# A change to a kernel

A Trainium2 kernel in Tile. Each change is traced through the code before it is run; then its result is given, and at the end why.

## The inputs

From the reference program:

~~~python
D_MODEL = 1024
BATCH = 1
SEQ = 256
DEPTH = 1
D_MIX = D_MODEL
D_A = D_MIX // 2
D_B = D_MIX - D_A
HEAD_CH = 64
N_HEADS_A = D_A // HEAD_CH
N_HEADS_B = D_B // HEAD_CH
CONV_A_WIDTH = 3
CONV_B_WIDTH = 31
D_IN = 3 * D_A + 2 * D_B
N_GROUPS = 4
EXPERTS_PER_GROUP = 8
N_EXPERTS = N_GROUPS * EXPERTS_PER_GROUP
TOP_K_IN_GROUP = 2
D_EXPERT = D_MODEL // 2
EPS = 1e-6
DEPTH_2 = 2
GRID_W = 64
Q_BLOCK = 128
ROPE_THETA = 10000.0
GQA_HEADS = 8
GQA_KV_HEADS = 2
GQA_GROUP = GQA_HEADS // GQA_KV_HEADS
GQA_HEAD_DIM = 64
GQA_WIDTH = GQA_HEADS * GQA_HEAD_DIM
GQA_KV_WIDTH = GQA_KV_HEADS * GQA_HEAD_DIM
MLA_HEADS = 8
MLA_Q_RANK = 256
MLA_KV_RANK = 128
MLA_NOPE_DIM = 64
MLA_ROPE_DIM = 32
MLA_V_DIM = 64
MLA_QK_DIM = MLA_NOPE_DIM + MLA_ROPE_DIM
MLA_WIDTH = MLA_HEADS * MLA_V_DIM
MIX_WIDTH = GQA_WIDTH + MLA_WIDTH
IN_SIZES = (GQA_WIDTH, GQA_KV_WIDTH, GQA_KV_WIDTH, MLA_Q_RANK, MLA_KV_RANK + MLA_ROPE_DIM)
IN_WIDTH = sum(IN_SIZES)
MEM_TOKENS = 256
MEM_HEADS = 4
def setup_inputs(seed=0):
    out = dict(first_inputs(seed))
    for name, value in second_inputs(seed + 1).items():
        if name != "x":
            out[name + "_2"] = value
    return out
def setup_inputs(seed=0):
    import zlib
    import numpy as np
    out = dict(_drawn_inputs(seed))
    spreads = {}
    factors = {'beta_a': 3.158,
     'norm_ffn_g': 2.953,
     'b_route_group': 8.0,
     'b_route_expert': 3.645,
     'gqa_q_norm_2': 6.07,
     'gqa_k_norm_2': 6.473,
     'mla_q_norm_2': 5.341,
     'mla_kv_norm_2': 3.224,
     'out_norm_gqa_2': 3.647,
     'out_norm_mla_2': 3.206,
     'ln_mem_2': 8.0,
     'ln_mem_kv_2': 8.0,
     'ln_ffn_2': 4.186,
     'ln_final_2': 2.788}
    for name, (base, spread) in spreads.items():
        noise = np.random.default_rng([zlib.crc32(name.encode()), seed]).standard_normal(out[name].shape)
        drawn = base * np.exp(spread * noise) if base else spread * noise
        out[name] = __import__('jax').numpy.asarray(drawn.astype(out[name].dtype))
    for name, factor in factors.items():
        out[name] = (out[name] * factor).astype(out[name].dtype)
    return out
~~~

## The kernel

This version passes the check below. Parts that the changes do not touch are left out, as marked.

~~~python
from contextlib import ExitStack
import numpy as np
import concourse.bass as bass
import concourse.tile as tile
from concourse import mybir
from concourse._compat import with_exitstack
F32 = mybir.dt.float32
F32R = mybir.dt.float32r
BF16 = mybir.dt.bfloat16
I32 = mybir.dt.int32
AF = mybir.ActivationFunctionType
OP = mybir.AluOpType
AX = mybir.AxisListType
PSUM = bass.MemoryType.PSUM
T = 256
D = 1024
EPS = 1e-6
E1, G1, S1 = 32, 2, 64
E2, G2, S2 = 16, 4, 32
CAP2 = 32
GQA_ORDER = [0, 4, 1, 5, 2, 6, 3, 7]
NBUF = 24
FLAT = 2048
N_GP = 26
PLAIN = (0, 8, 9)
PV_COLS = [("norm_mix", 8), ("conv_a", 12), ("conv_b", 124), ("conv_bias", 4), ("ln_g", 4), ("ln_b", 4),
           ("beta", 8), ("norm_ffn", 8), ("norm_final", 8), ("ln_final", 8), ("route_bias", 36)]
for _l in range(2):
    PV_COLS += [(f"ln_mix{_l}", 8), (f"onorm{_l}", 8), (f"mla_q{_l}", 2), (f"mla_kv{_l}", 1), (f"ln_mem{_l}", 8),
                (f"ln_mem_kv{_l}", 8), (f"ln_ffn{_l}", 8), (f"gq{_l}", 128), (f"gk{_l}", 128)]
C_COLS = [("ident", 128), ("tri", 128), ("iota", 64), ("hind", 2), ("w4", 4), ("cosg", 128), ("sing", 128),
          ("cosm", 64), ("sinm", 64)]
def _offsets(cols):
    out, at = {}, 0
    for name, width in cols:
        out[name] = (at, width)
        at += width
    return out, at
PV_AT, PV_N = _offsets(PV_COLS)
C_AT, C_N = _offsets(C_COLS)
class WeightStream:
    def __init__(self, nc, pool, nbuf):
        self.nc, self.pool, self.nbuf = nc, pool, nbuf
        self.src, self.tiles = [], []
        self.used = self.freed = 0
        self.spare, self.count = [], 0
    def add(self, aps):
        self.src += aps
    def pump(self):
        while len(self.tiles) < len(self.src) and len(self.tiles) - self.freed < self.nbuf:
            ap = self.src[len(self.tiles)]
            t = self.pool.tile([128, FLAT], F32, tag="w", name=f"w{len(self.tiles)}")
            if ap is not None:
                self.nc.sync.dma_start(t[:, :ap.shape[1]], ap)
            self.tiles.append(t)
    def take(self, n):
        r = self.tiles[self.used:self.used + n]
        assert len(r) == n
        self.used += n
        return r
    def low(self):
        return self.spare.pop(0) if self.spare else self.again()
    def again(self):
        self.count += 1
        return self.pool.tile([128, FLAT], F32, tag="w", name=f"again{self.count}")
    def done(self, n):
        self.freed += n
        self.pump()
class Pieces:
    def __init__(self, buf, width):
        self.at = [buf[:, i:i + width] for i in range(0, buf.shape[1], width)]
        self.i = -1
    def __add__(self, other):
        self.at += other.at
        return self
    def next(self):
        self.i += 1
        return self.at[self.i % len(self.at)]
@with_exitstack
def kernel_body(ctx: ExitStack, tc: tile.TileContext, x, mem, pv, cst, wr1, wr2, win, wout,
                           w1, w3, w2, mx, memkv, wg, wu, wd, out, stop=None):
    nc = tc.nc
    V, A, PE, GP = nc.vector, nc.scalar, nc.tensor, nc.gpsimd
    ctx.enter_context(tc.manual_schedule())
    per = ctx.enter_context(tc.tile_pool(name="per", bufs=1))
    ring = ctx.enter_context(tc.tile_pool(name="ring", bufs=NBUF))
    sm = ctx.enter_context(tc.tile_pool(name="sm", bufs=2))
    psum = ctx.enter_context(tc.tile_pool(name="psum", bufs=8, space=PSUM))
    def bank(shape, name):
        return psum.tile(shape, F32, tag="ps", name=name)
    ws = WeightStream(nc, ring, NBUF)
    ws.add([None] * 12 + [win[i] for i in range(7)] + [None] + [win[7], wout[0], win[8], win[9]]
           + [wout[i] for i in range(1, 4)])
    def moe_chunks(G, wa, wb, wc, g):
        es = range(g * G, g * G + G)
        return [w[e, h] for w in (wa, wb, wc) for h in range(2) for e in es]
    OVER_AT, MEM_AT = E1 // G1 - 2, 8
# ... lines 98 to 106 left out
    for l in range(2):
        m = [mx[l, i, :, :w] for i, w in enumerate(MX_WIDTHS)]
        ws.add([None] * 9 + m[0:5] + [None] * 3 + m[5:7] + [None] * 4 + m[7:13] + [None] * 3 + m[13:15] + [None] * 2)
        for g in range(E2 // G2):
            if l == 0 and g == E2 // G2 - 1:
                ws.add([None] * 3)
            ws.add(moe_chunks(G2, wg[l], wu[l], wd[l], g))
            if l == 0 and g == 0:
                ws.add([mem, None, None] + [memkv[1, i] for i in range(4)])
    x_sb = per.tile([128, 2, D], F32, name="x_sb")
    c_sb = per.tile([128, C_N], F32, name="c_sb")
    pv_sb = per.tile([128, PV_N], F32, name="pv_sb")
# ... lines 119 to 122 left out
    wr1_sb = per.tile([128, 8, 36], F32, name="wr1_sb")
    wr2_sb = per.tile([128, 2, 8, 16], F32, name="wr2_sb")
# ... lines 125 to 127 left out
    half = per.tile([128, 16], F32, name="half")
    V.memset(half, -0.5)
    ones = per.tile([128, 128], F32, name="ones")
    V.memset(ones, 1.0)
    raw = [per.tile([128, D // 2], F32, name=f"raw{i}") for i in range(2)]
    junk_a, junk_v = (t.bitcast(BF16) for t in raw)
    def P(name):
        at, w = PV_AT[name]
        return pv_sb[:, at:at + w]
    def C(name):
        at, w = C_AT[name]
        return c_sb[:, at:at + w]
    ident = C("ident")
    def tsl(tt):
        return slice(tt * 128, (tt + 1) * 128)
    def mm(o, l, r, start, stop):
        PE.matmul(o, lhsT=l, rhs=r, start=start, stop=stop, skip_group_check=True)
    def mm3(o, x, w, start, stop):
        mm(o, x[0], w[0], start, False)
        mm(o, x[0], w[1], False, False)
        mm(o, x[1], w[0], False, stop)
    def split_high(src, high, copy=A.copy):
        copy(high.bitcast(F32R), src)
    def split_low(src, high, eng):
        low = ws.low()[:, :src.shape[1]]
        eng.tensor_tensor(low.bitcast(F32R), src, high, op=OP.subtract)
        return low
    def parts(*t):
        return [a.bitcast(F32R) for a in t]
    def chunk_parts(low, high, pattern, **kw):
        return [a.rearrange(pattern, **kw) for a in parts(high, low)]
    def split_chunk(src, high, eng, pattern, copy=A.copy, **kw):
        split_high(src, high, copy)
        return chunk_parts(split_low(src, high, eng), high, pattern, **kw)
    def bc(ap, n):
        return ap.unsqueeze(len(ap.shape)).to_broadcast(list(ap.shape) + [n])
    def power(r):
        GP.tensor_tensor(r, r, half[:, :r.shape[1]], op=OP.pow)
    def rsqrt(o, a):
        h = sm.tile(a.shape, F32, name="rs_h")
        t = sm.tile(a.shape, F32, name="rs_t")
        V.tensor_scalar(o.bitcast(I32), a.bitcast(I32), -0.5, float(0x5F3759DF), op0=OP.mult, op1=OP.add)
        V.tensor_scalar(h, a, -0.5, None, op0=OP.mult)
        for _ in range(3):
            V.tensor_tensor(t, o, o, op=OP.mult)
            V.tensor_tensor(t, t, h, op=OP.mult)
            V.scalar_tensor_tensor(o, t, 1.5, o, op0=OP.add, op1=OP.mult)
    def stats(src, name="r"):
        ss = sm.tile([128, 2], F32, name="ss")
        A.activation(junk_a, src[:, 0, :], AF.Square, accum_out=ss[:, 0:1])
        V.scalar_tensor_tensor(junk_v, src[:, 1, :], 1.0, src[:, 1, :], op0=OP.mult, op1=OP.mult,
                               accum_out=ss[:, 1:2])
        r = sm.tile([128, 2], F32, name=name)
        V.tensor_scalar(r, ss, 1.0 / D, EPS, op0=OP.mult, op1=OP.add)
        power(r)
        return r
# ... lines 184 to 199 left out
    def transposed(src, gain, dst):
        for tt in range(2):
            for b in range(2):
                transpose_bank(src, tt, b, gain, dst, b == 1)
    def split_scaled(src, g, low, high):
        A.activation(high.bitcast(F32R), src, AF.Copy, scale=g)
        V.scalar_tensor_tensor(low.bitcast(F32R), src, g, high, op0=OP.mult, op1=OP.subtract)
    def split_half(b, low, high):
        for tt in range(2):
            at = (slice(None), slice(4 * b, 4 * b + 4), tsl(tt))
            t = raw[tt].rearrange("p (k t) -> p k t", k=4)
            A.copy(high[at].bitcast(F32R), t)
            V.tensor_tensor(low[at].bitcast(F32R), t, high[at], op=OP.subtract)
    def transposed_half(src, gain, b, low, high):
        for tt in range(2):
            transpose_bank(src, tt, b, gain, None, False)
        split_half(b, low, high)
    def squares_half(ss, h):
        sl = slice(h * 512, h * 512 + 512)
        for tt in range(2):
            A.activation(junk_a[:, 0:512], x_sb[:, tt, sl], AF.Square, accum_out=ss[:, tt, h:h + 1])
    def mean_power(ss, name):
        r = sm.tile([128, 2], F32, name=name)
        V.tensor_tensor(r, ss[:, :, 0], ss[:, :, 1], op=OP.add)
        V.tensor_scalar(r, r, 1.0 / D, EPS, op0=OP.mult, op1=OP.add)
        power(r)
        return r
    def add_residual(ps, tt, h, scale=None):
        xs = x_sb[:, tt, h * 512:(h + 1) * 512]
        if scale is None:
            V.tensor_tensor(xs, ps, xs, op=OP.add)
        else:
            V.scalar_tensor_tensor(xs, ps, scale, xs, op0=OP.mult, op1=OP.add)
    def mixer1():
        with tc.tile_pool(name="m1", bufs=1) as wk:
            xn = ws.take(1)[0].rearrange("p (t d) -> p t d", t=2)
            h32, hT_h, hT_l, us, prods, abuf = ws.take(6)
            h32, hT_h, hT_l = (t.rearrange("p (k t) -> p k t", k=8) for t in (h32, hT_h, hT_l))
            hR = parts(hT_h, hT_l)
            high = ws.take(4)
            ws.spare = ws.take(1)
# ... lines 241 to 245 left out
            ss = sm.tile([128, 2], F32, name="ss")
            r = sm.tile([128, 2], F32, name="r")
            u_pad = wk.tile([128, 4, T + 30], F32, name="u_pad")
            GP.memset(u_pad[:, :, 0:15], 0.0)
            GP.memset(u_pad[:, :, T + 15:T + 30], 0.0)
            p_pad = wk.tile([128, 2, T + 2], F32, name="p_pad")
# ... lines 252 to 262 left out
            transposed(xn, P("norm_mix"), h32)
            ws.done(1)
            wcur = {}
            def split_win(c, eng):
                wcur[c] = split_chunk(ws.take(1)[0], high[c % 4], eng, "p (b k c) -> p b k c", b=2, k=8)
            def split_h():
                for b in range(2):
                    for tt in range(2):
                        at = (slice(None), slice(4 * b, 4 * b + 4), tsl(tt))
                        A.copy(hT_h[at].bitcast(F32R), h32[at])
                        V.tensor_tensor(hT_l[at].bitcast(F32R), h32[at], hT_h[at], op=OP.subtract)
            def block(j):
                c = j // 2
                p = bank([128, T], "proj")
                for k in range(8):
                    if c in PLAIN:
                        mm(p, wcur[c][:, j % 2, k, :], h32[:, k, :], k == 0, k == 7)
                    else:
                        mm3(p, [t[:, j % 2, k, :] for t in wcur[c]], [t[:, k, :] for t in hR], k == 0, k == 7)
                if j % 2:
                    ws.done(1)
                return p
            def tap(i, j):
                return P("conv_b")[:, i * 31 + j:i * 31 + j + 1]
            def conv_vector(i, taps, o):
                acc = [o, accs.next()]
                for n, j in enumerate(taps):
                    src = u_pad[:, i, j:j + T]
                    if n < 2:
                        A.activation(acc[n], src, AF.Identity, scale=tap(i, j),
                                     bias=0.0 if n else P("conv_bias")[:, i:i + 1])
                    else:
                        V.scalar_tensor_tensor(acc[n % 2], src, tap(i, j), acc[n % 2], op0=OP.mult, op1=OP.add)
                    yield
                V.tensor_tensor(acc[0], acc[0], acc[1], op=OP.add)
            def conv_scalar(i, taps, o):
                acc = [o, raw[1][:, T:2 * T]]
                for n, j in enumerate(taps):
                    src = u_pad[:, i, j:j + T]
                    if n < 2:
                        A.activation(acc[n], src, AF.Copy, scale=tap(i, j))
                    else:
                        t = prods.next()
                        A.activation(t, src, AF.Copy, scale=tap(i, j))
                        GP.tensor_tensor(acc[n % 2], acc[n % 2], t, op=OP.add)
                    yield
                GP.tensor_tensor(acc[0], acc[0], acc[1], op=OP.add)
            def steps(gen, n=1000):
                for _ in range(n):
                    if next(gen, "end") == "end":
                        return
            def b_products(i):
                pg = block(2 * i)
                sg = abuf[6 + i % 2]
                A.activation(sg, pg, AF.Sigmoid)
                pu = block(2 * i + 1)
                return i, pu, sg
            def b_gate(i, pu, sg):
                V.tensor_tensor(u_pad[:, i, 15:15 + T], pu, sg, op=OP.mult)
            va = {}
            def a_block(i, n):
                p = block(8 + 3 * i + n)
                t = abuf[3 * (i % 2) + n]
                A.copy(t, p)
                va[i, n] = t
            def a_conv(i):
                w = P("conv_a")
                c0 = va[i, 0]
                V.tensor_tensor(p_pad[:, i % 2, 1:1 + T], va[i, 1], c0, op=OP.mult)
                V.tensor_scalar(c0, p_pad[:, i % 2, 0:T], w[:, 3 * i:3 * i + 1], None, op0=OP.mult)
                for j in range(1, 3):
                    V.scalar_tensor_tensor(c0, p_pad[:, i % 2, j:j + T], w[:, 3 * i + j:3 * i + j + 1], c0,
                                           op0=OP.mult, op1=OP.add)
                V.tensor_tensor(y[:, 0, i, :], va[i, 2], c0, op=OP.mult)
            def a_square(i):
                A.activation(sqA[:, i, :], y[:, 0, i, :], AF.Square)
            rv = sm.tile([128, 2], F32, name="rv")
            def ln_mean():
                pm = bank([128, T], "mean")
                for i in range(4):
                    mm(pm, ones, u[:, i, :], i == 0, i == 3)
                for i in range(4):
                    V.scalar_tensor_tensor(u[:, i, :], pm, -1.0 / 512, u[:, i, :], op0=OP.mult, op1=OP.add)
                    A.activation(sq[:, i, :], u[:, i, :], AF.Square)
            def ln_var():
                p = bank([128, 2], "var")
                for tt in range(2):
                    for i in range(4):
                        mm(p[:, tt:tt + 1], sq[:, i, tsl(tt)], ones[:, 0:1], i == 0, i == 3)
                V.tensor_scalar(rv, p, 1.0 / 512, EPS, op0=OP.mult, op1=OP.add)
                power(rv)
            def ln_apply():
                p = bank([128, T], "rvb")
                for tt in range(2):
                    mm(p[:, tsl(tt)], rv[:, tt:tt + 1].to_broadcast([128, 128]), ident, True, True)
                for i in range(4):
                    V.tensor_tensor(u[:, i, :], u[:, i, :], p, op=OP.mult)
                    A.activation(y[:, 1, i, :], u[:, i, :], AF.Silu, scale=P("ln_g")[:, i:i + 1],
                                 bias=P("ln_b")[:, i:i + 1])
                    A.activation(sq[:, i, :], y[:, 1, i, :], AF.Square)
            def head_stats(part, b):
                ph = bank([128, 2, 4], "hst")
                for ii in range(2):
                    for tt in range(2):
                        mm(ph[:, tt, 2 * ii:2 * ii + 2], (sq if part else sqA)[:, 2 * b + ii, tsl(tt)], C("hind"),
                           True, True)
                rh = sm.tile([128, 8], F32, name="rh")
                V.tensor_scalar(rh, ph.rearrange("p a b -> p (a b)"), EPS, None, op0=OP.add)
                power(rh)
                return rh.rearrange("p (t h) -> p t h", t=2)
            def head_apply(part, b, rh):
                pb = bank([128, 2, T], "rhb")
                for ii in range(2):
                    for tt in range(2):
                        for n in range(2):
                            mm(pb[n * 64:n * 64 + 64, ii, tsl(tt)],
                               rh[:, tt, 2 * ii + n:2 * ii + n + 1].to_broadcast([128, 64]), ident, True, True)
                ts = [accs.next() for _ in range(2)]
                for ii in range(2):
                    i = 2 * b + ii
                    V.scalar_tensor_tensor(ts[ii], y[:, part, i, :], P("beta")[:, 4 * part + i:4 * part + i + 1],
                                           pb[:, ii, :], op0=OP.mult, op1=OP.mult)
                    A.copy(yn[0][:, part, i, :].bitcast(F32R), ts[ii])
                for ii in range(2):
                    at = (slice(None), part, 2 * b + ii)
                    V.tensor_tensor(yn[1][at].bitcast(F32R), ts[ii], yn[0][at], op=OP.subtract)
            y = yn = yR = None
            wo = []
            def split_wout(eng):
                i = len(wo)
                wo.append(split_chunk(ws.take(1)[0], high[i + 2], eng, "p (b n) -> p b n", b=2))
            def out_part(part, b, tt, h):
                for ii in range(2):
                    mm3(po[tt][h], [t[:, part, 2 * b + ii, tsl(tt)] for t in yR],
                        [t[:, ii, h * 512:(h + 1) * 512] for t in wo[2 * part + b]],
                        part == 0 and b == 0 and ii == 0, part == 1 and b == 1 and ii == 1)
            def plain_win(c):
                wcur[c] = ws.take(1)[0].rearrange("p (b k c) -> p b k c", b=2, k=8)
# ... lines 401 to 407 left out
            c0 = conv_vector(0, range(31), u[:, 0, :])
            steps(c0, 2)
            split_win(4, GP)
            steps(c0, 11)
            g1 = b_products(1)
            split_win(5, GP)
            b_gate(*g1)
            steps(c0, 12)
            g2 = b_products(2)
            split_win(6, GP)
            b_gate(*g2)
            steps(c0)
            c1 = conv_vector(1, range(31), u[:, 1, :])
            steps(c1, 6)
            g3 = b_products(3)
            y = ws.take(1)[0].rearrange("p (a i t) -> p a i t", a=2, i=4)
            split_win(7, GP)
            b_gate(*g3)
            part = raw[1][:, 0:T]
            cut = 31 - N_GP
            c3 = conv_scalar(3, range(cut, 31), part)
            steps(c3, 6)
            steps(c1)
            a_block(0, 0)
            a_block(0, 1)
            a_block(0, 2)
            a_conv(0)
            c2 = conv_vector(2, range(31), u[:, 2, :])
            steps(c2, 6)
            a_block(1, 0)
            steps(c3, 4)
            a_block(1, 1)
            steps(c3, 4)
            a_block(1, 2)
            a_conv(1)
            steps(c2)
            steps(c3, 4)
            a_block(2, 0)
            steps(c3, 4)
            a_block(2, 1)
            for i in range(2):
                a_square(i)
            split_wout(GP)
            steps(c3)
            plain_win(8)
            a_block(2, 2)
            rh = head_stats(0, 0)
            a_conv(2)
            a_square(2)
            a_block(3, 0)
            if cut:
                c3 = conv_vector(3, range(cut), u[:, 3, :])
                steps(c3)
                V.tensor_tensor(u[:, 3, :], u[:, 3, :], part, op=OP.add)
            plain_win(9)
            split_wout(GP)
            a_block(3, 1)
            a_block(3, 2)
            a_conv(3)
            a_square(3)
            yn = [ws.again().rearrange("p (a i t) -> p a i t", a=2, i=4) for _ in range(2)]
            yR = parts(*yn)
            ws.done(2)
            ln_mean()
            late = ws.take(2)
            split_high(late[0], high[0])
            head_apply(0, 0, rh)
            ln_var()
            rh = head_stats(0, 1)
            po = [[bank([128, 512], "wo") for _ in range(2)] for _ in range(2)]
            def late_low(i):
                wo.append(chunk_parts(split_low(late[i], high[i], V), high[i], "p (b n) -> p b n", b=2))
            for h in range(2):
                out_part(0, 0, 0, h)
            late_low(0)
            ln_apply()
            out_part(0, 0, 1, 0)
            head_apply(0, 1, rh)
            split_high(late[1], high[1])
            out_part(0, 0, 1, 1)
            rh = [head_stats(1, 0)]
            late_low(1)
            out_part(0, 1, 0, 0)
            rh.append(head_stats(1, 1))
            for tt, h in ((0, 1), (1, 0)):
                out_part(0, 1, tt, h)
            head_apply(1, 0, rh[0])
            out_part(0, 1, 1, 1)
            head_apply(1, 1, rh[1])
            for h in range(2):
                for tt in range(2):
                    out_part(1, 0, tt, h)
            lg = Logits(router_weights(P("norm_ffn"), wr1_sb, 36))
            for h in range(2):
                for tt in range(2):
                    out_part(1, 1, tt, h)
                    add_residual(po[tt][h], tt, h)
                    if h and tt == 0:
                        lg.transpose(0)
                lg.squares(h)
            ws.done(14)
            lg.begin()
            lg.products(0)
            lg.transpose(1)
            lg.products(1)
            ws.done(1)
            return lg
    def moe(G, S, E, gain, r, posm1, cw, hooks, nxt=None):
        ng = E // G
        with tc.tile_pool(name="moe", bufs=1) as wk:
# ... lines 518 to 523 left out
            def gather(j):
                es = slice(j * G, (j + 1) * G)
                oh, xo = (t[:, 0:256].rearrange("p (t g s) -> p t g s", t=2, g=G) for t in raw)
                ow = wk.tile([128, 2, G, S], F32, name="ow")
# ... lines 528 to 540 left out
            def up(xg):
                p = bank([128, 512], "up")
                for hf in range(2):
                    w = [c.rearrange("p (k f) -> p k f", k=4) for c in ws.take(G)]
                    for kk in range(4):
                        k = 4 * hf + kk
                        for s in range(G):
                            mm(p[s * S:(s + 1) * S, :], xg[:, k, s * S:(s + 1) * S], w[s][:, kk, :], k == 0, k == 7)
                    ws.done(G)
                return p
            def combine(j, c, yt, h):
                for tt in range(2):
                    mm(acc[tt][h], c[:, tsl(tt)], yt[:, h, :], j == 0, j == ng - 1)
            ow = gather(0)
            prev = None
            for j in range(ng):
                if nxt and j + 1 == ng:
                    nxt.begin()
                pg = up(xg)
                A.activation(si, pg, AF.Silu)
                pu = up(xg)
                V.tensor_tensor(si, si, pu, op=OP.mult)
                if prev is not None:
                    for h in range(2):
                        combine(*prev, h)
# ... lines 566 to 568 left out
                c = wk.tile([128, 256], F32, name="c")
# ... lines 570 to 576 left out
                yt = wk.tile([128, 2, 512], F32, name="yt")
                ws_d = [c_.rearrange("p (f n) -> p f n", f=4) for c_ in ws.take(2 * G)]
                last = j + 1 == ng
                for h in range(2):
                    pd = bank([128, 512], "dn")
                    w = ws_d[h * G:(h + 1) * G]
                    early = last and h and nxt and G == 4
                    for ss in (range(G // 2), range(G // 2, G)) if early else (range(G),):
                        for f in range(4):
                            for s in ss:
                                mm(pd[s * S:(s + 1) * S, :], at[:, f, s * S:(s + 1) * S], w[s][:, f, :], f == 0,
                                   f == 3)
                        if early and ss[0] == 0:
                            nxt.first_half()
                    ws.done(G)
                    if last and h and nxt:
                        nxt.weights()
                    if h and not (last and nxt):
                        A.copy(yt[:, h, :], pd)
                    else:
                        V.tensor_copy(yt[:, h, :], pd)
                    if last:
                        if h and nxt and not early:
                            nxt.first_half()
                        combine(j, c, yt, h)
                        for tt in range(2):
                            add_residual(acc[tt][h], tt, h)
                if last:
                    ws.done(1)
                    if nxt:
                        nxt.second_half()
# ... lines 608 to 610 left out
    def router_weights(gain, w_sb, n):
        GP.tensor_tensor(w_sb, w_sb, bc(gain, n), op=OP.mult)
        return w_sb
    class Logits:
        def __init__(self, wgt):
            self.wgt, self.n = wgt, wgt.shape[2]
            self.xT = ws.take(1)[0].rearrange("p (k t) -> p k t", k=8)
            self.ss = sm.tile([128, 2, 2], F32, name="ss_rt")
        def begin(self):
            self.pl = [bank([128, self.n], "lg") for _ in range(2)]
        def squares(self, h):
            squares_half(self.ss, h)
        def transpose(self, h):
            for tt in range(2):
                transpose_bank(x_sb, tt, h, None, self.xT, tt == 1)
        def products(self, h):
            for tt in range(2):
                for k in range(4 * h, 4 * h + 4):
                    mm(self.pl[tt], self.xT[:, k, tsl(tt)], self.wgt[:, k, :], k == 0, k == 7)
        def scale(self):
            return mean_power(self.ss, "r_rt")
    def positions(M, posm1, E):
        p = bank([128, 2, E], "pos")
        mm(p[:, 0, :], C("tri"), M[:, 0, :], True, True)
        mm(p[:, 1, :], ones, M[:, 0, :], True, False)
        mm(p[:, 1, :], C("tri"), M[:, 1, :], False, True)
        V.tensor_tensor(posm1, p, M, op=OP.mult)
    def route1(posm1, cw, lg):
        with tc.tile_pool(name="r1", bufs=1) as wk:
            pl, r = lg.pl, lg.scale()
            L = wk.tile([128, 2, 36], F32, name="L")
# ... lines 642 to 644 left out
            mg = wk.tile([128, 2], F32, name="mg")
            V.tensor_reduce(mg, L[:, :, 0:4], axis=AX.X, op=OP.max)
            eq = wk.tile([128, 2, 4], F32, name="eq")
# ... lines 648 to 650 left out
            first = wk.tile([128, 2], F32, name="first")
            V.tensor_reduce(first, eq, axis=AX.X, op=OP.max)
            pen = wk.tile([128, 2, 4], F32, name="pen")
            for tt in range(2):
                V.tensor_scalar(pen[:, tt, :], eq[:, tt, :], first[:, tt:tt + 1], -1e30, op0=OP.is_lt, op1=OP.mult)
            Lm = wk.tile([128, 2, 40], F32, name="Lm")
# ... lines 657 to 660 left out
            top = wk.tile([128, 2, 8], F32, name="top")
            t2 = wk.tile([128, 2, 8], F32, name="t2")
            GP.memset(t2, -3e38)
            Z = wk.tile([128, 2, 40], F32, name="Z")
# ... lines 665 to 669 left out
            M = wk.tile([128, 2, 32], F32, name="M")
            V.tensor_scalar(M, Z[:, :, 0:32], 3e38, None, op0=OP.is_equal)
            sub = wk.tile([128, 2, 36], F32, name="sub")
# ... lines 673 to 678 left out
            sg = wk.tile([128, 2], F32, name="sg")
            V.tensor_reduce(sg, sub[:, :, 0:4], axis=AX.X, op=OP.add)
            se = wk.tile([128, 2], F32, name="se")
# ... lines 682 to 686 left out
    def route2(posm1, cw, lg):
        with tc.tile_pool(name="r2", bufs=1) as wk:
            pl, r = lg.pl, lg.scale()
            nb = wk.tile([128, 2], F32, name="nb")
# ... lines 691 to 693 left out
            aff = wk.tile([128, 2, 16], F32, name="aff")
            se = wk.tile([128, 2], F32, name="se")
# ... lines 696 to 703 left out
            affT = wk.tile([16, T], F32, name="affT_sb")
            V.tensor_copy(affT, pt)
            m8 = wk.tile([16, 8], F32, name="m8")
# ... lines 707 to 709 left out
            sel = wk.tile([16, T], F32, name="sel")
            V.tensor_scalar(sel, affT, 0.0, None, op0=OP.is_lt)
            pos = wk.tile([16, T], F32, name="pos")
# ... lines 713 to 720 left out
    memory = {}
    def memory_kv(l):
        def run():
# ... lines 724 to 731 left out
            transposed(m_sb, P(f"ln_mem_kv{l}"), mT)
            ws.done(1)
            w = [c.rearrange("p (b k c) -> p b k c", b=2, k=8) for c in ws.take(2)]
            for h in range(4):
# ... lines 736 to 738 left out
                A.copy(kT[:, h, :], p)
            ws.done(2)
            w = [c.rearrange("p (k n) -> p k n", k=4) for c in ws.take(2)]
            for tt in range(2):
# ... lines 743 to 745 left out
                V.tensor_copy(v_mem[:, tt, :], p)
            ws.done(3)
            memory.update(kT=kT, v=v_mem)
        return run
    def overflow(posm1, cw, r):
        def run():
            with tc.tile_pool(name="ov", bufs=1) as wk:
# ... lines 753 to 757 left out
                cv = wk.tile([128, 2, 1], F32, name="cv")
                cov = wk.tile([128, 2, E1], F32, name="cov")
                V.tensor_scalar(cov, posm1, float(S1), None, op0=OP.is_gt)
                flag = wk.tile([128, 1], F32, name="flag")
# ... lines 762 to 765 left out
                fi = wk.tile([1, 1], I32, name="fi")
                V.tensor_copy(fi, pb[0][0:1, 0:1])
                some = nc.values_load(fi[0:1, 0:1], min_val=0, max_val=128)
                with tc.If(some > 0):
                    for tt in range(2):
                        A.activation(xr[:, tt, :], x_sb[:, tt, :], AF.Copy, scale=r[:, tt:tt + 1])
                    with tc.For_i(0, E1, 1) as e:
                        V.tensor_copy(cv, cov[:, :, bass.ds(e, 1)])
                        for tt in range(2):
# ... lines 775 to 782 left out
                            for wx, p in ((w1, pb[2]), (w3, pb[3])):
                                for hf in range(2):
                                    nc.sync.dma_start(wt, wx[bass.ds(e, 1), hf].rearrange("a p f -> p (a f)"))
                                    for kk in range(4):
                                        k = 4 * hf + kk
                                        mm(p, hT[:, k, :], wt[:, kk * 512:(kk + 1) * 512], k == 0, k == 7)
                                sg.append(p)
                            A.activation(act, sg[0], AF.Silu)
                            V.scalar_tensor_tensor(act, act, cv[:, tt, :], sg[1], op0=OP.mult, op1=OP.mult)
# ... lines 792 to 796 left out
                            for h in range(2):
# ... lines 798 to 800 left out
                                add_residual(pd[h], tt, h)
                ws.done(3)
        return run
    class Start2:
        def __init__(self, l):
            self.l = l
        def begin(self):
            l = self.l
            self.hT = [t.rearrange("p (k t) -> p k t", k=8) for t in ws.take(2)]
            self.hR = parts(self.hT[1], self.hT[0])
            self.tb = ws.take(1)[0]
            self.gain = P(f"ln_mix{l}")
            self.ss = [sm.tile([128, 2, 2], F32, name=f"ssm{i}") for i in range(2 - l)]
            if l == 0:
                self.gain = sm.tile([128, 8], F32, name="gg")
# ... lines 816 to 821 left out
            for n, key in (("k", "gk"), ("q", "gq")):
                gv = P(f"{key}{l}").rearrange("p (a c) -> p a c", a=2)
                cg = sm.tile([128, 2, 64], F32, name=f"cg{n}", bufs=1)
                sg = sm.tile([128, 2, 64], F32, name=f"sg{n}", bufs=1)
# ... lines 826 to 828 left out
        def weights(self):
            self.bufs = ws.take(3) + [self.tb]
            self.high = ws.take(5)
            ws.spare = ws.take(1)
            self.kv = ws.take(1)[0]
            split_high(self.kv, self.high[0])
        def first_half(self):
            transposed_half(x_sb, self.gain, 0, *self.hT)
        def gained(self, b):
            squares_half(self.ss[0], b)
            if self.l == 0:
                cols = slice(b * 512, (b + 1) * 512)
                for tt in range(2):
                    GP.tensor_tensor(x_sb[:, tt, cols], x_sb[:, tt, cols], self.tb[:, cols], op=OP.mult)
        def second_half(self):
            q = ws.take(2)
            high = self.high
            split_high(q[0], high[1])
            self.gained(0)
            self.wkv = chunk_parts(split_low(self.kv, high[0], V), high[0], "p (k n) -> p k n", k=8)
# ... lines 849 to 851 left out
            for tt in range(2):
                transpose_bank(x_sb, tt, 1, self.gain, None, False)
            split_high(q[1], high[2])
            split_half(1, *self.hT)
            self.gained(1)
# ... lines 857 to 863 left out
            self.wa = [split_chunk(ws.take(1)[0][:, :1664], high[3 + i][:, :1664], GP if i else V, "p (k n) -> p k n",
                                   k=4) for i in range(2)]
    def proj_half(p, x, tt, b, w, steps=(0, 1)):
        xh, xl = (t[:, 4 * b:4 * b + 4, tsl(tt)] for t in x)
        wh, wl = (t if t.shape[1] == 4 else t[:, 4 * b:4 * b + 4, :] for t in w)
        for k in range(4):
            if 0 in steps:
                mm(p, xh[:, k, :], wh[:, k, :], b == 0 and k == 0, False)
                mm(p, xl[:, k, :], wh[:, k, :], False, False)
        for k in range(4):
            if 1 in steps:
                mm(p, xh[:, k, :], wl[:, k, :], False, b == 1 and k == 3)
    def mixer2(l, begun):
        with tc.tile_pool(name="m2", bufs=1) as wk, tc.tile_pool(name="m2b", bufs=2) as wb:
# ... lines 878 to 881 left out
            def two(buf):
                return buf.rearrange("p (a b) -> p a b", a=2)
            wq = begun.wq
            r = mean_power(begun.ss[0], "r_mix")
            if l == 0:
                r0, r = r, sm.tile([128, 2], F32, name="r_mix2")
# ... lines 888 to 901 left out
            def rope(dst, src, n, tab, tt, hw, last, tmp):
                cg, sg = tab
                w = 2 * hw
                s3 = src.rearrange("p (h c) -> p h c", h=n)
                a, b = (t[:, :n * w].rearrange("p (h c) -> p h c", h=n) for t in (tmp.next(), tmp.next()))
                def tab_(t, lo, hi):
                    return t[:, tt:tt + 1, lo:hi].to_broadcast([128, n, hi - lo])
                V.tensor_tensor(a, s3, tab_(cg, 0, w), op=OP.mult)
                V.tensor_tensor(b[:, :, 0:hw], s3[:, :, hw:w], tab_(sg, 0, hw), op=OP.mult)
                V.tensor_tensor(b[:, :, hw:w], s3[:, :, 0:hw], tab_(sg, hw, w), op=OP.mult)
                last.tensor_tensor(dst, a, b, op=OP.add)
# ... lines 913 to 919 left out
            vg = wk.tile([128, 2, 128], F32, name="vg")
# ... lines 921 to 924 left out
            for tt in range(2):
# ... lines 926 to 929 left out
                A.activation(vg[:, tt, :], p[:, 128:256], AF.Copy, scale=r[:, tt:tt + 1])
            ws.done(1)
            rk = wk.tile([128, 4], F32, name="rk")
            V.tensor_reduce(rk, lbuf[:, 1536:1792].rearrange("p (a c) -> p a c", a=4), axis=AX.X, op=OP.add)
# ... lines 934 to 943 left out
            scg = wk.tile([128, 2, 8], F32, name="scg")
            for tt in range(2):
# ... lines 946 to 952 left out
                power(scg[:, tt, :])
            ws.done(2)
            kr = wk.tile([128, 2, 32], F32, name="kr")
            sl = wk.tile([128, 2, 2], F32, name="sl")
            def latent(tt):
                p = bank([128, 416], "latp")
                for b in range(2):
                    proj_half(p, hR, tt, b, wa[b])
                return p
            def latent_out(tt, p):
                V.tensor_copy(lat[:, tt, :], p[:, 0:384])
                A.activation(junk_a[:, 0:256], p[:, 0:256], AF.Square, scale=r[:, tt:tt + 1],
                             accum_out=sl[:, 0, tt:tt + 1])
                A.activation(junk_a[:, 0:128], p[:, 256:384], AF.Square, scale=r[:, tt:tt + 1],
                             accum_out=sl[:, 1, tt:tt + 1])
                A.activation(kr[:, tt, :], p[:, 384:416], AF.Copy, scale=r[:, tt:tt + 1])
# ... lines 969 to 973 left out
            pl = latent(1)
            ws.done(4)
            for b in range(2):
                p = bank([128, 2, T], "qgp")
# ... lines 978 to 985 left out
            def scores(u):
                ps = [bank([128, 2, T], "sc") for _ in range(2)]
                for i in range(2):
                    for tt in range(2):
                        if u < 4:
                            rows_ = slice(i * 64, i * 64 + 64)
                            mm(ps[i][:, tt, :], qgT[rows_, u, tsl(tt)], kgT[rows_, :], True, True)
                        else:
                            h = 2 * (u - 4) + i
                            mm(ps[i][:, tt, :], qmT[:, h, tsl(tt)], kmT[:, h, :], True, True)
                scale = scg[:, :, 2 * u:2 * u + 2].rearrange("p t i -> p i t") if u < 4 else scm
                return softmax_max(ps, scale)
            def softmax_max(ps, scale):
                n = len(ps)
                nb = wb.tile([128, n, 2], F32, name="nb", bufs=4)
                sums = wb.tile([128, n, 2], F32, name="sums", bufs=4)
                es = []
                for i in range(n):
                    V.tensor_reduce(nb[:, i, :], ps[i], axis=AX.X, op=OP.max, negate=True)
                V.tensor_tensor(nb, nb, scale, op=OP.mult)
                return ps, scale, nb, sums
            def softmax_exp(ps, scale, nb, sums):
                es = []
                for i in range(len(ps)):
                    e = two(pieces.next())
                    for tt in range(2):
                        A.activation(e[:, tt, :], ps[i][:, tt, :], AF.Exp, scale=scale[:, i, tt:tt + 1],
                                     bias=nb[:, i, tt:tt + 1], accum_out=sums[:, i, tt:tt + 1])
                    es.append(e)
                return es, sums
            def normalise(es, sums):
                V.reciprocal(sums, sums)
                for i, e in enumerate(es):
                    for tt in range(2):
                        V.tensor_scalar(e[:, tt, :], e[:, tt, :], sums[:, i, tt:tt + 1], None, op0=OP.mult)
                return es
# ... lines 1022 to 1044 left out
            scm = wk.tile([128, 2, 2], F32, name="scm")
# ... lines 1046 to 1064 left out
            def mla_T(b):
                for src, dst in ((km, kmT), (qm, qmT)):
                    p = bank([96, 2, T], "mtp")
                    for hh in range(2):
                        for tt in range(2):
                            PE.transpose(p[:, hh, tsl(tt)], src[:, tt, 2 * b + hh, :], ident)
                    A.copy(dst[:, 2 * b:2 * b + 2, :], p)
            mT = [t.rearrange("p (k t) -> p k t", k=8) for t in ws.take(2)]
            mR = parts(mT[1], mT[0])
            r_o = wk.tile([128, 2, 2], F32, name="r_o")
            def transposed_weights(es, act):
                out_ = []
                for i, e in enumerate(es):
# ... lines 1078 to 1084 left out
                    else:
                        V.tensor_copy(eT, p)
                    out_.append(eT)
                return out_
            def attend_values(u, eTs):
# ... lines 1090 to 1095 left out
                sq = wb.tile([128, T], F32, name="sq")
# ... lines 1097 to 1102 left out
            def out_stats(part):
                p = bank([128, 2], "sso")
                for tt in range(2):
                    mm(p[:, tt:tt + 1], sqs[part][:, tsl(tt)], ones[:, 0:1], True, True)
                V.tensor_scalar(r_o[:, part, :], p, 1.0 / 512, EPS, op0=OP.mult, op1=OP.add)
                power(r_o[:, part, :])
            wo, wm = [], []
            def out_proj(part, tt, h):
                p = bank([128, 512], "wo")
                for k in range(4):
                    kk = 4 * part + k
                    mm3(p, [t[:, kk, tsl(tt)] for t in mR],
                        [t[:, kk % 2, h * 512:(h + 1) * 512] for t in wo[kk // 2]], k == 0, k == 3)
                add_residual(p, tt, h, r_o[:, part, tt:tt + 1])
            def split_wo(copy):
                i = len(wo)
                wo.append(split_chunk(ws.take(1)[0], high[i], GP, "p (k n) -> p k n", copy=copy, k=2))
            low_rank(0)
            if l == 0:
# ... lines 1122 to 1125 left out
            low_rank(1)
            ws.done(3)
            for u in range(8):
                eTs = transposed_weights(norm, ())
# ... lines 1130 to 1138 left out
                if u == 3:
                    ws.done(3)
                if u == 4:
                    out_stats(0)
                if u in (0, 1, 4, 5):
                    split_wo(A.copy if u > 1 else V.tensor_copy)
                if u >= 4:
                    out_proj(0, u % 2, u // 6)
            wm.append(split_chunk(ws.take(1)[0], high[4], V, "p (b k c) -> p b k c", b=2, k=8))
            out_stats(1)
            wm.append(split_chunk(ws.take(1)[0], high[0], V, "p (b k c) -> p b k c", b=2, k=8))
            ws.done(3)
            hT = [t.rearrange("p (k t) -> p k t", k=8) for t in ws.take(2)]
            hR = parts(hT[1], hT[0])
            qo_buf = ws.take(1)[0]
            ss = sm.tile([128, 2, 2], F32, name="ssm0")
            for h in range(2):
# ... lines 1156 to 1160 left out
                squares_half(ss, h)
            ws.done(6)
            if stop == f"mix{l}":
                return
            r = mean_power(ss, "r_mem")
            sc = wk.tile([128, 1, 2], F32, name="sc_mem")
# ... lines 1167 to 1172 left out
            def mem_q(h):
                p = bank([128, T], "qmem")
                for k in range(8):
                    mm3(p, [t[:, h % 2, k, :] for t in wm[h // 2]], [t[:, k, :] for t in hR], k == 0, k == 7)
                V.tensor_copy(qT[:, h, :], p)
            def mem_scores(h):
                p = bank([128, 2, T], "scm")
                for tt in range(2):
                    mm(p[:, tt, :], qT[:, h, tsl(tt)], kT[:, h, :], True, True)
                return softmax_exp(*softmax_max([p], sc))
            def mem_values(h, eT):
                p = bank([128, T], "omem")
                for mk in range(2):
                    mm(p, v_mem[:, mk, h * 128:(h + 1) * 128], eT[:, mk, :], mk == 0, mk == 1)
                A.copy(oTh[:, h, :].bitcast(F32R), p)
                V.tensor_tensor(oT[:, h, :].bitcast(F32R), p, oTh[:, h, :], op=OP.subtract)
            def mem_out(h, hh):
                if not acc_m:
                    acc_m.extend(bank([128, 512], "wom") for _ in range(4))
                for tt in range(2):
                    mm3(acc_m[2 * tt + hh], [t[:, h, tsl(tt)] for t in oR],
                        [t[:, h % 2, hh * 512:(hh + 1) * 512] for t in wo_m[h // 2]], h == 0, h == 3)
                    if h == 3:
                        add_residual(acc_m[2 * tt + hh], tt, hh)
# ... lines 1197 to 1232 left out
    def gain_row(gain, h):
        p = bank([128, 512], "grow")
        for k in range(4):
            kk = 4 * h + k
            mm(p[:, k * 128:(k + 1) * 128], gain[:, kk:kk + 1].to_broadcast([128, 128]), ident, True, True)
        return p
    def dump():
        for tt in range(2):
            nc.sync.dma_start(out[tsl(tt), :], x_sb[:, tt, :])
# ... lines 1242 to 1244 left out
    with tc.tile_pool(name="rt", bufs=1) as rt:
        posm1 = rt.tile([128, 2, E1], F32, name="posm1")
        cw = rt.tile([128, 2, E1], F32, name="cw")
# ... lines 1248 to 1252 left out
    for l in range(2):
# ... lines 1254 to 1256 left out
        with tc.tile_pool(name="rt", bufs=1) as rt:
            posm1 = rt.tile([128, 2, E2], F32, name="posm2")
            cw = rt.tile([128, 2, E2], F32, name="cw2")
# ... lines 1260 to 1271 left out
MX_WIDTHS = [2048, 2048, 2048, 1664, 1664, 1536, 1024] + [2048] * 4 + [2048] * 2 + [2048] * 2
def _layout(i):
    f = np.float32
    n = {k: np.asarray(v) for k, v in i.items()}
    def chan(v):
        return v.reshape(-1, 128).T
    def rep(v):
        return np.broadcast_to(v.reshape(1, -1), (128, v.size))
    def kmajor(w):
        return w.reshape(-1, 128, w.shape[-1]).transpose(1, 0, 2)
    def blocks(w, cols):
        k = kmajor(w)
        return np.stack([k[:, :, c:c + 128] for c in cols], 1)
# ... lines 1285 to 1305 left out
    def angles(rot):
        rows = T // 64
        row = np.repeat(np.arange(rows, dtype=f), 64)
        col = np.tile(np.arange(64, dtype=f), rows)
        ax = rot // 2
        inv = f(10000.0) ** (-np.arange(0, ax, 2, dtype=f) / f(ax))
        a = np.concatenate([row[:, None] * inv, col[:, None] * inv], -1).astype(f)
        c, s = np.cos(a), np.sin(a)
        c, s = np.concatenate([c, c], 1), np.concatenate([-s, s], 1)
        return [t.reshape(2, 128, rot).transpose(1, 0, 2).reshape(128, 2 * rot) for t in (c, s)]
# ... lines 1316 to 1332 left out
    def experts(w):
        r = w.reshape(w.shape[:-2] + (2, 4, 128, w.shape[-1]))
        return np.moveaxis(r, -2, -3).reshape(w.shape[:-2] + (2, 128, FLAT))
    def halves(w):
        r = w.reshape(w.shape[:-2] + (4, 128, 2, 512))
        return np.moveaxis(r, (-4, -2), (-2, -4)).reshape(w.shape[:-2] + (2, 128, FLAT))
# ... lines 1339 to 1352 left out
        parts = [kv, q[:, :4], q[:, 4:], a[:, :4], a[:, 4:], qb, kvb, o[:, 0:2], o[:, 2:4], o[:, 4:6], o[:, 6:8],
                 mq[:, 0:2], mq[:, 2:4], mo[:, 0:2], mo[:, 2:4]]
# ... lines 1355 to 1358 left out
        memkv.append(np.stack([t.reshape(128, FLAT) for t in (mk[:, 0:2], mk[:, 2:4], mv[:, :4], mv[:, 4:])]))
# ... lines 1360 to 1363 left out
_INS = ["x", "mem", "pv", "cst", "wr1", "wr2", "win", "wout", "w1", "w3", "w2", "mx", "memkv", "wg", "wu",
        "wd"]
_OUTS = [((T, D), "float32")]
def kernel(**inputs):
# ... lines 1368 to 1372 left out
    for name in _INS:
        a = np.ascontiguousarray(laid[name])
        arrays[f"in_{name}_dram"] = a
        args.append(nc.dram_tensor(f"in_{name}_dram", a.shape, mybir.dt.from_np(a.dtype), kind="ExternalInput").ap())
    for i, (shape, dtype) in enumerate(_OUTS):
        dt = mybir.dt.from_np(np.dtype(dtype))
        args.append(nc.dram_tensor(f"out_{i}_dram", shape, dt, kind="ExternalOutput").ap())
# ... lines 1380 to 1384 left out
~~~

## The check

Each version is built for the chip and then run in the instruction-level simulator with its race detector on. The run must end, and the outputs must be finite and agree with the reference within bounds. A version can fail by a data race, a semaphore race, a deadlock, NaN or inf, wrong values, a read of memory that it has not written, or a refusal by the build. The simulator fills memory that was never written with NaN and refuses most reads of bytes that still belong to an earlier tile. Tile gives a tile its slot at its first write; tiles of one tag take their slots in the order in which the code first writes them, while other ready work may be reordered; a deadlock over slots is found when the kernel is built.

## Change 1, to the kernel above

~~~diff
--- before.py
+++ after.py
@@ -21,7 +21,7 @@
 GQA_ORDER = [0, 4, 1, 5, 2, 6, 3, 7]
 NBUF = 24
 FLAT = 2048
-N_GP = 26
+N_GP = 31
 PLAIN = (0, 8, 9)
 PV_COLS = [("norm_mix", 8), ("conv_a", 12), ("conv_b", 124), ("conv_bias", 4), ("ln_g", 4), ("ln_b", 4),
            ("beta", 8), ("norm_ffn", 8), ("norm_final", 8), ("ln_final", 8), ("route_bias", 36)]
~~~

### Trace

1. The diff has one hunk: the constant `N_GP` goes from 26 to 31. In the printed code it is read only in `cut = 31 - N_GP` inside `mixer1`. That value feeds `conv_scalar(3, range(cut, 31), part)`, the test `if cut:` and `conv_vector(3, range(cut), u[:, 3, :])`. The buffers touched include `raw[1]` (the accumulators), `prods`, `u_pad[:, 3, :]`, `u[:, 3, :]` and the piece that `conv_vector` takes from `accs`. No tag, shape, bank or explicit semaphore changes.

2. Values: before, cut = 5, so the scalar generator took taps 5..30 (26 taps) and the vector one took taps 0..4. After, cut = 0, so the scalar generator takes taps 0..30 (31 taps) and the vector range would be empty.

3. Do the new taps stay in bounds? For j = 0, `src = u_pad[:, i, j:j + T]` is columns 0..255, and for j = 30 it is 30..285, inside the width T + 30 = 286. Columns 0..14 and 271..285 come from the two `GP.memset` lines, and 15..270 of channel 3 come from `b_gate(*g3)`, which the code issues before `c3` is created. Every byte read has a writer, so this place closes. The index of `tap(3, j)` is 93..123, below the 124 columns of `conv_b`.

4. How does the generator advance? The calls are `steps(c3, 6)`, four of `steps(c3, 4)`, then `steps(c3)`. That is 6 + 16 = 22 yields, and the last call runs the remaining 9. In n = 0 and n = 1 the ScalarE activation initialises `acc[0]` = `raw[1][:, 0:256]` and `acc[1]` = `raw[1][:, 256:512]`. From n = 2 on, a ScalarE product goes to `prods.next()` and a GpSimd add accumulates it. All are SBUF operands. After n = 30 the line `GP.tensor_tensor(acc[0], acc[0], acc[1], op=OP.add)` leaves the whole sum in `part`. Five more trips round `prods` are ordinary tile dependencies, which Tile orders. No race appears here.

5. Where does `part` go? The only printed consumer is `V.tensor_tensor(u[:, 3, :], u[:, 3, :], part, op=OP.add)`, which stands inside `if cut:`. With cut = 0 the block is skipped whole: `conv_vector(3, ...)` is never made, its `steps(c3)` is not called, and the add is not issued. The finished sum stays in `raw[1]`, and the bias of channel 3, which only `conv_vector` adds through `P("conv_bias")`, is never applied.

6. Does anything else write `u[:, 3, :]` first? The printed writers are `conv_vector(0, ..., u[:, 0, :])`, the same for 1 and 2, the skipped block for 3, and then `ln_mean` and `ln_apply`, which read before they write. The definition of `u` and lines 401 to 407 are left out; they are not guessed at. The name `us` from `ws.take(6)` suggests a slot of the ring, but the exact backing is not printed. The first 12 stream entries are `None`, for which `pump` issues no DMA, so no load fills such a slot either.

7. What reads it? After the skipped block, `ln_mean()` runs `mm(pm, ones, u[:, i, :], i == 0, i == 3)` for i = 0..3. Trips 0, 1, 2 read the completed convolutions. Trip 3 reads `u[:, 3, :]`, 256 columns on 128 partitions with no write behind them. The all-ones stationary sums over partitions, so fill of NaN would spread to all of `pm`, and `V.scalar_tensor_tensor(u[:, i, :], pm, ...)` would spread it to all four channels. No scheduling could supply a write that was never issued.

8. The remaining places: the PSUM allocations are unchanged, and `ws.done` counts do not depend on cut. `accs` advances one fewer time, since the `conv_vector` call took `accs.next()`; later `head_apply` takes other pieces, but Tile's dependencies order their reuse. No slot deadlock follows.

9. Weighing: the unwritten read of `u[:, 3, :]` in `ln_mean` is certain on every schedule and comes first. NaN downstream would be its consequence, and wrong values would be the outcome only if an unseen line initialised that quarter of `u`. The forecast is a failure by a read of memory never written.

Verdict before the run: it reads memory that it has not written, or goes out of bounds (chance of passing: 2 in 100).

### Result

The version read memory that it had not written, or went out of bounds.

~~~text
RuntimeError: Attempt to read data for sbuf tensor w4_82 (id: 15) accessed memory that's potentially conflicting with
  - w0_78 (line 52, id: 11)
~~~

## Trying a fix

Step 7 found this read: in `ln_mean`, `u[:, 3, :]` has no writer once `cut` is 0. The message reads `w4_82`, the slot that `take(6)` names `us`, likely behind `u`; its unwritten bytes still belong to `w0_78`, the earlier tile `xn`.

~~~diff
--- before.py
+++ after.py
@@ -460,4 +460,6 @@
                 steps(c3)
                 V.tensor_tensor(u[:, 3, :], u[:, 3, :], part, op=OP.add)
+            else:
+                V.tensor_scalar(u[:, 3, :], part, P("conv_bias")[:, 3:4], None, op0=OP.add)
             plain_win(9)
             split_wout(GP)
~~~

With `cut` at 0 the new branch writes all 256 columns of `u[:, 3, :]` from the finished 31-tap sum in `part` and adds the bias that only `conv_vector` carried. `N_GP` stays 31. No tile or space is added. What remains open is that `accs` now advances once less, over pieces whose definition is left out, and that the sum is rounded in another order. Both look harmless. Chance of passing: 90 in 100.

The patched version passed the check.

The run confirms that the added write of `u[:, 3, :]` is enough in the simulator; the patched version was not run on a chip. The patch cures the fault, keeps `N_GP = 31` and adds one VectorE instruction where `cut` is 0. It does not cover `N_GP = 30`: with `cut` at 1, `conv_vector` writes only `acc[0]`, yet its closing add also reads `acc[1]`. No run tried that value.

## Why change 1 failed

The deciding rule, from the stated check: the simulator refuses most reads of bytes that still belong to an earlier tile, the matmul's read of `u[:, 3, :]` in `ln_mean` among them. A tile's slot covers all its bytes, while writes to some columns leave the others as the earlier tile left them.

Before the change, cut = 5 kept the block under `if cut:` alive, and it wrote channel 3 ahead of the unconditional loop in `ln_mean`.

A chip would give wrong values too (not run): by the code, the finished sum in `raw[1]` is never used and channel 3 enters the mean as leftover data.

The trace in hindsight. Steps 5 to 7 decided it. The counts hold: 22 yields then 9, columns 0 to 285, taps 93 to 123.

Step 7's "fill of NaN would spread" names the wrong content: the bytes read still belonged to an earlier tile, so the read was refused. Step 9's forecast is the class that the Result gives; it did not foresee that an earlier tile still held the bytes.

Step 6 left the backing of `u` open. The Result supports the ring slot named `us`, and the pass of the patched version, which adds only the write of channel 3, bears out that this write was what was missing. The unapplied bias in step 5 is a real second loss, which the patched version makes good in the same instruction.

To carry over. When a constant moves all of a split computation to one side, check whether an emptied `if` also held the merge, the bias and the first write of a buffer that later code reads unconditionally.
